# A change to a kernel

A Trainium2 kernel in Tile. Each change is traced through the code before it is run; then its result is given, and at the end why.

## The inputs

From the reference program:

~~~python
D_MODEL = 1024
BATCH = 1
SEQ = 1024
DEPTH = 1
DEC_BATCH = 8
DEC_SEQ = 4
PAST_LEN = 4096
PAGE_SIZE = 128
HEAD_DIM = 128
SWA_GROUPS = ((128, 1), (512, 4), (2048, 16))
N_SWA = 3
SWA_HEADS = 4
SWA_BAND = 128
GLA_HEADS = 4
GLA_DK = 64
GLA_DV = 128
GLA_RANK = 16
GLA_TAU = 16.0
GLA_CHUNK = 64
MEM_LEN = 256
MEM_HEADS = 4
BRANCH_W = 512
N_BRANCH = 3
D_FF = 2816
ROPE_THETA = 10000.0
EPS = 1e-6
NEG = -1e30
SPLIT_SIZES = (3 * N_SWA * SWA_HEADS * HEAD_DIM,
               GLA_HEADS * GLA_DK,
               GLA_HEADS * GLA_DK,
               GLA_HEADS * GLA_DV,
               GLA_HEADS * GLA_DV,
               GLA_RANK,
               MEM_HEADS * HEAD_DIM)
SPLIT_POINTS = tuple(sum(SPLIT_SIZES[:i + 1]) for i in range(len(SPLIT_SIZES) - 1))
D_IN = sum(SPLIT_SIZES)
kernel_name = 'hybrid_dilated_gla_memory_decode_step'
~~~

The reference program's inputs, by name, type and shape:

~~~text
x_prompt: float32 [1, 1024, 1024]
x_sample: float32 [8, 4, 1024]
mem_prompt: float32 [1, 256, 1024]
cache_swa0: float32 [1, 8, 128, 2, 4, 128]
cache_swa1: float32 [1, 8, 512, 2, 4, 128]
cache_swa2: float32 [1, 8, 2048, 2, 4, 128]
cache_mem_kv: float32 [1, 8, 256, 2, 4, 128]
state_gla: float32 [1, 8, 4, 64, 128]
g_ffn1: float32 [1, 1024]
w_ffn1_in: float32 [1, 1024, 5632]
w_ffn1_out: float32 [1, 2816, 1024]
g_mix: float32 [1, 1024]
w_in: float32 [1, 1024, 6672]
w_gla_a2: float32 [1, 16, 256]
b_gla_a: float32 [1, 256]
g_gla_out: float32 [1, 128]
w_gate: float32 [1, 1024, 3072]
w_branch: float32 [1, 3, 512, 1024]
w_out: float32 [1, 1024, 1024]
g_mem: float32 [1, 1024]
w_mem_kv: float32 [1, 1024, 1024]
g_ffn2: float32 [1, 1024]
w_ffn2_in: float32 [1, 1024, 5632]
w_ffn2_out: float32 [1, 2816, 1024]
g_final: float32 [1024]
~~~

## The kernel

This version passes the check below. Parts that the changes do not touch are left out, as marked.

~~~python
import math
from collections import deque
from contextlib import ExitStack
import numpy as np
import concourse.bass as bass
import concourse.tile as tile
from concourse import mybir
from concourse.masks import make_identity
F32 = mybir.dt.float32
F32R = mybir.dt.float32r
U8 = mybir.dt.uint8
I32 = mybir.dt.int32
# ... lines 13 to 17 left out
D = 1024
KD = D // 128
# ... lines 20 to 23 left out
T = SEQ + NS
NC = 3
C = T // NC
DFF = 2816
NF = DFF // 128
E = 128
H = 4
G = 3
DK = 64
CH = 64
NB = SEQ // 128
# ... lines 35 to 39 left out
RES = (1, 4, 8)
COL_Q, COL_K, COL_V = 0, G * H * E, 2 * G * H * E
COL_GQ = 3 * G * H * E
COL_GK = COL_GQ + H * DK
COL_GV = COL_GK + H * DK
COL_GR = COL_GV + H * E
COL_GA = COL_GR + H * E
COL_MQ = COL_GA + 16
HC = T // 4
KH = KD // 2
HID_BLOCKS = (4, 4, 4, 4, 3, 3)
NSLAB = 34
QUOTA = (1, 1, 1, 1)
WBUFS = (2, 2, 2)
def cs(c, nch=NC):
    return slice(c * (T // nch), (c + 1) * (T // nch))
def pieces(n):
    return ((0, 0, 128), (128, 0, 128), (n - 128, 384 - n, 128))
class Core:
    def __init__(self, tc, ctx, A, O):
        self.tc, self.nc, self.A, self.O = tc, tc.nc, A, O
        nc = self.nc
        self.cp = ctx.enter_context(tc.tile_pool(name="consts", bufs=1))
        self.wp = ctx.enter_context(tc.tile_pool(name="weights", bufs=2))
        self.tp = ctx.enter_context(tc.tile_pool(name="temps", bufs=2))
        self.sp = ctx.enter_context(tc.tile_pool(name="slabs", bufs=NSLAB))
        self.pp = ctx.enter_context(tc.tile_pool(name="psum", bufs=4, space=PSUM))
        self.dp = ctx.enter_context(tc.tile_pool(name="scratch", bufs=1, space=DRAM))
# ... lines 68 to 78 left out
        self.streams = [deque() for _ in QUOTA]
        self.later = deque()
    def tick(self):
        for q, s in zip(QUOTA, self.streams):
            for _ in range(q):
                while s:
# ... lines 85 to 89 left out
    def step(self):
        while self.later:
            try:
                next(self.later[0])
                return
            except StopIteration:
                self.later.popleft()
    def finish(self):
        while self.later:
            self.step()
    def flush(self):
        while any(self.streams):
            self.tick()
    def gains(self, names):
        nc = self.nc
        n = sum(self.A[x].shape[1] // 128 for x in names)
        rows = self.cp.tile([n, 128], F32, name="gain_rows")
        cols = self.cp.tile([128, n], F32, name="gain_cols")
        out, i = [], 0
        for x in names:
            m = self.A[x].shape[1] // 128
            nc.scalar.dma_start(rows[i:i + m], self.A[x].rearrange("o (k p) -> (o k) p", p=128))
            out.append(cols[:, i:i + m])
            i += m
        ps = self.aux()[:, :n]
        nc.tensor.transpose(ps, rows, self.ident[:n, :n])
        nc.vector.tensor_copy(cols, ps)
        return out
    def const(self, name, shape, dt=F32):
        t = self.cp.tile(list(shape), dt, name=name)
        self.nc.sync.dma_start(t, self.A[name])
        return t
    def slab(self, name, dt=F32):
        return self.sp.tile([128, T], dt, tag="s", bufs=NSLAB, name=name)
    def t352(self, name):
        return self.tp.tile([128, C], F32, tag="t352", bufs=7, name=name)
    def t264(self, name):
        return self.tp.tile([128, HC], F32, tag="t352", bufs=7, name=name)
# ... lines 128 to 131 left out
    def acc(self):
        return self.pp.tile([128, 512], F32, tag="acc", bufs=4, name="acc")
    def aux(self):
        return self.pp.tile([128, 512], F32, tag="aux", bufs=4, name="aux")
    def raw_weights(self, src, kt, cols):
        raw = self.wp.tile([128, 1024], F32, tag="raw", bufs=WBUFS[0], name="raw")
        self.nc.sync.dma_start(raw[:, :kt * cols].rearrange("p (k c) -> p k c", k=kt), src)
        return raw
    def weights(self, src, kt, cols, slabs=False, raw=None):
        nc = self.nc
        n = kt * cols
        raw = raw or self.raw_weights(src, kt, cols)
        if slabs:
            hi, lo = self.slab("swh", F32R), self.slab("swl", F32R)
        else:
            hi = self.wp.tile([128, 1024], F32R, tag="whi", bufs=WBUFS[1], name="whi")
            lo = self.wp.tile([128, 1024], F32R, tag="wlo", bufs=WBUFS[2], name="wlo")
        nc.scalar.copy(hi[:, :n], raw[:, :n])
        nc.vector.tensor_sub(lo[:, :n], raw[:, :n], hi[:, :n].bitcast(F32))
        hv = hi[:, :n].rearrange("p (k c) -> p k c", k=kt)
        lv = lo[:, :n].rearrange("p (k c) -> p k c", k=kt)
        return [hv[:, i] for i in range(kt)], [lv[:, i] for i in range(kt)]
    def product(self, ps, w, x, first=True, last=True, more=False):
        (wh, wl), (xh, xl) = w, x
        n = len(wh)
        mm = self.nc.tensor.matmul
        for k in range(n):
            mm(ps, wh[k], xh[k], start=first and k == 0, stop=False, skip_group_check=more)
            mm(ps, wh[k], xl[k], start=False, stop=False, skip_group_check=more)
            mm(ps, wl[k], xh[k], start=False, stop=last and k == n - 1, skip_group_check=more)
    def split(self, hi, lo, x, lo_eng=None):
        self.nc.scalar.copy(hi, x)
        (lo_eng or self.nc.gpsimd).tensor_sub(lo, x, hi.bitcast(F32))
# ... lines 165 to 175 left out
    def squares(self, ssq, hv, first):
        nc = self.nc
        if first:
            nc.scalar.activation(ssq, hv, AF.Square)
        else:
            sq = self.tp.tile([128, C], F32, tag="sq", bufs=2, name="sq")[:, :hv.shape[1]]
            nc.scalar.activation(sq, hv, AF.Square)
            nc.gpsimd.tensor_add(ssq, ssq, sq)
    def new_ssq(self, n=C):
        return self.tp.tile([128, C], F32, tag="ssq", bufs=2, name="ssq")[:, :n]
    def rsqrt(self, ssq):
        nc = self.nc
        n = ssq.shape[1]
        y, t = (self.small(f"rq{i}", n) for i in "yt")
        nc.vector.tensor_scalar(t, ssq, 1.0 / D, EPS, op0=ALU.mult, op1=ALU.add)
        nc.gpsimd.tensor_tensor(y, t, self.half.to_broadcast([128, n]), op=ALU.pow)
        return y
    def token_ssq(self, ssq):
        ps = self.aux()[:, :3]
        for i, (t, _, _) in enumerate(pieces(ssq.shape[1])):
            self.nc.tensor.matmul(ps[:, i:i + 1], ssq[:, t:t + 128], self.ones, start=True, stop=True)
        return ps
    def spread(self, parts):
        ps = self.aux()
        at = 0
# ... lines 201 to 206 left out
    def normed(self, h, c, r, g, x):
        nc = self.nc
        for k in range(KD):
            xn = self.t512("xn")[:, :C]
            nc.vector.scalar_tensor_tensor(xn, h[k][:, cs(c)], g[:, k:k + 1], r, op0=ALU.mult, op1=ALU.mult)
            self.split(x[0][k][:, cs(c)], x[1][k][:, cs(c)], xn, nc.vector if k % 2 else nc.gpsimd)
    def norm_steps(self, ssq, then):
        yield
        yield
        yield
        with self.tc.high_priority():
            y = self.rsqrt(self.token_ssq(ssq))
        yield
        yield
        yield
        with self.tc.high_priority():
            r = self.spread([(y[:, i:i + 1], a, b) for i, (_, a, b) in enumerate(pieces(ssq.shape[1]))])
        then(r)
    def pair(self, name, n=KD):
        hi = [self.slab(f"{name}h{i}", F32R) for i in range(n)]
        lo = [self.slab(f"{name}l{i}", F32R) for i in range(n)]
        return hi, lo
def norm_after(k, h, g, x):
    def start(c):
        ssq = k.new_ssq()
        def feature(n):
            k.squares(ssq, h[n][:, cs(c)], n == 0)
            if n == KD - 1:
                if not x:
                    x.append(k.pair("x"))
                k.later.append(k.norm_steps(ssq, lambda r: k.normed(h, c, r, g, x[0])))
        return feature
    return start
def chunk(x, c, nch=NC):
    return [v[:, cs(c, nch)] for v in x[0]], [v[:, cs(c, nch)] for v in x[1]]
class Forms:
    def __init__(self, k):
        self.k = k
        self.three = [[None] * KH, [None] * KH]
        self.last = [[None] * (KH // 2), [None] * (KH // 2)]
        self.normed = [None] * 4
        self.column = {}
    def chunk(self, c, h, r, g, in_place):
# ... lines 250 to 262 stand in the diff
                if i % 2 == 0:
                    self.last[p][i // 2] = k.slab("xs3", F32R)
                js = 5, 6
            else:
                self.three[p][i] = [k.slab("xs0", F32R)]
                js = 0, 1
            for j, kk in zip(js, (i, i + KH)):
                k.split(*self.at(p, i, j), x[kk], nc.gpsimd if kk < KH else nc.vector)
        self.normed[c] = x
    def at(self, p, i, j):
        if j == 6:
            two = self.last[p][i // 2][:, i % 2 * 2 * HC:(i % 2 + 1) * 2 * HC]
            return two[:, :HC], two[:, HC:]
        t = self.three[p][i][{0: 0, 1: 0, 4: 1, 5: 1, 2: 2, 3: 2}[j]]
        n = j % 2 * HC
        return t[:, n:n + HC], t[:, 2 * HC + n:3 * HC + n]
    def sums(self, p):
        k, nc = self.k, self.k.nc
        first, x = self.normed[2 * p:2 * p + 2]
        n = 2 * HC
        for i in range(KH):
            x11, x21, x12, x22 = first[i], first[i + KH], x[i], x[i + KH]
            a = k.slab("xt")
            t2, t1, t3, t4 = (a[:, j * HC:(j + 1) * HC] for j in range(4))
            nc.gpsimd.tensor_sub(t1, x12, x11)
            nc.gpsimd.tensor_sub(t3, x22, x12)
            nc.vector.tensor_sub(t2, x22, t1)
            nc.vector.tensor_sub(t4, x21, t2)
            self.three[p][i].append(k.slab("xs1", F32R))
            s = self.three[p][i][1:]
            k.split(s[1][:, :n], s[1][:, n:], a[:, :n], nc.vector)
            k.split(s[0][:, :n], s[0][:, n:], a[:, n:], nc.gpsimd)
            yield
        self.normed[2 * p:2 * p + 2] = None, None
    def plain(self, c):
        p, js = c // 2, (5, 6) if c % 2 else (0, 1)
        return [[self.at(p, i, j)[part] for j in js for i in range(KH)] for part in range(2)]
    def form(self, p, j):
        return [[self.at(p, i, j)[part] for i in range(KH)] for part in range(2)]
def weight_forms(k, a, b):
    nc = k.nc
    n = KH * 128
    a1, a2, b1, b2 = a[:, :n], a[:, n:2 * n], b[:, :n], b[:, n:2 * n]
    s1, s2, s3, s4 = (k.t512(f"ws{i}") for i in range(1, 5))
    nc.gpsimd.tensor_add(s1, b1, b2)
    nc.gpsimd.tensor_sub(s2, s1, a1)
    nc.gpsimd.tensor_sub(s3, a1, b1)
    nc.gpsimd.tensor_sub(s4, a2, s2)
    out = []
    for i, x in enumerate((a1, a2, s2, s1, s3, b2, s4)):
        if i in (0, 2):
            t = k.wp.tile([128, 1024], F32R, tag="whi", bufs=WBUFS[1], name="whi")
        elif i in (1, 3):
            t = k.wp.tile([128, 1024], F32R, tag="wlo", bufs=WBUFS[2], name="wlo")
        else:
            t = k.slab("swf", F32R)
        k.split(t[:, :n], t[:, n:2 * n], x, nc.vector)
        out.append([[t[:, o + j * 128:o + (j + 1) * 128] for j in range(KH)] for o in (0, n)])
    return out
def pair_products(k, w, x, done, apart=False):
    nc = k.nc
    one, three = [None, None], [None, None]
    keep = [{}, {}]
    def copy(p, name):
        t = keep[p][name] = k.t264(name)
        nc.scalar.copy(t, one[p])
    for n in range(14):
        j, p = (n % 7, n // 7) if apart else (n // 2, n % 2)
        if apart and n in (0, 7):
            while x.normed[2 * p] is not None and k.later:
                k.step()
        if j == 0:
            one[p] = k.acc()[:, :HC]
        if j == 3:
            three[p] = k.acc()[:, :HC]
        ps = k.aux()[:, :HC] if j == 1 else three[p] if j in (3, 6) else one[p]
        k.product(ps, w[j], x.form(p, j), first=j in (0, 1, 3), more=j in (2, 4, 5, 6))
        if j == 0:
            copy(p, "p1")
        elif j == 1:
            done("a1", p, ps, keep[p]["p1"])
        elif j == 2:
            copy(p, "u2")
        elif j == 4:
            copy(p, "u3")
            done("b2", p, three[p], keep[p]["u3"])
        elif j == 5:
            done("b1", p, ps, None)
# ... lines 351 to 374 stand in the diff
    for i in which:
        n = 128 if i < NB else NS
        xt = k.slab("xt")[:n, :D]
        src = k.A["x_prompt"][0, i * 128:(i + 1) * 128] if i < NB else k.A["x_sample"].rearrange("b t d -> (b t) d")
# ... lines 379 to 385 stand in the diff
    nc.gpsimd.memset(sq, 0.0)
    for i in at:
        xt, n, c = rows[i], rows[i].shape[0], i - at[0]
        half = xt[:, :512]
        nc.scalar.activation(k.t512("xjunk")[:n], half, AF.Square, accum_out=sq[:n, c:c + 1])
        half = xt[:, 512:]
        nc.vector.tensor_tensor_reduce(k.t512("xjunk")[:n], half, half, 1.0, 0.0, ALU.mult, ALU.add,
                                       sq[:n, 5 + c:6 + c])
    sq2 = k.small("xsq2", 5)
    with k.tc.high_priority():
        nc.vector.tensor_add(sq2, sq[:, 0:5], sq[:, 5:10])
        y = k.rsqrt(sq2)
    for i in at:
        x.column[i] = y[:rows[i].shape[0], i - at[0]:i - at[0] + 1]
    for at0, at1 in ((0, 4), (4, 5)) if p == 0 else ((5, 8), (8, 9)):
        for f in range(KD):
            ps = k.aux() if f % 2 else k.acc()
            w = 0
            for i in range(at0, at1):
# ... lines 405 to 415 stand in the diff
        t0, t1 = c * HC, (c + 1) * HC
# ... lines 417 to 424 stand in the diff
        k.nc.sync.dma_start(xt[i], k.A["mem_prompt"][0, i * 128:(i + 1) * 128])
    return xt
def mem_kv(k, xt, g, ktd, vd):
    nc, A = k.nc, k.A
    out = k.O["mem_kv_prompt"][0, 0]
    for _ in range(8):
        yield
# ... lines 432 to 441 left out
    for _ in range(4):
# ... lines 443 to 445 left out
    for f in range(0, KD, 2):
        ps = k.aux().rearrange("p (k t) -> p k t", k=2)
# ... lines 448 to 450 left out
        xn = k.t512("mxn").rearrange("p (k t) -> p k t", k=2)
        for j in range(2):
            nc.vector.tensor_scalar(xn[:, j], ps[:, j], g[:, f + j:f + j + 1], None, op0=ALU.mult)
        k.split(hi[f // 4][:, f % 4:f % 4 + 2], lo[f // 4][:, f % 4:f % 4 + 2], xn, nc.vector)
        yield
    xh = [hi[f // 4][:, f % 4] for f in range(KD)]
    xl = [lo[f // 4][:, f % 4] for f in range(KD)]
# ... lines 458 to 464 stand in the diff
        kt = k.t352("mkt")[:, :MEM]
        nc.scalar.copy(kt, ps)
        nc.sync.dma_start(ktd[h * E:(h + 1) * E], kt)
        yield
        pt = k.aux()
        for i in range(2):
            nc.tensor.transpose(pt[:, i * 128:(i + 1) * 128], kt[:, i * 128:(i + 1) * 128], k.ident)
        for i in range(2):
            nc.vector.tensor_copy(ktok[i][:, h * E:(h + 1) * E], pt[:, i * 128:(i + 1) * 128])
    for i in range(2):
# ... lines 475 to 481 stand in the diff
            k.product(pv[i], ([x[:, t] for x in xh[f:f + 2]], [x[:, t] for x in xl[f:f + 2]]), (wh, wl),
                      first=f == 0, last=f == KD - 2)
    for i in range(2):
        v = k.t512("mv")
        nc.scalar.copy(v, pv[i])
        nc.sync.dma_start(vd[i * 128:(i + 1) * 128], v)
        nc.sync.dma_start(out[i * 128:(i + 1) * 128, 1].rearrange("t h e -> t (h e)"), v)
def norm_forms_after(k, h, g, x, hd):
    def start(c):
        ssq = k.new_ssq(HC)
        def feature(n):
            hv = h[n][:, cs(c, 4)]
            with k.tc.high_priority():
# ... lines 495 to 501 stand in the diff
    nc = k.nc
    nk = len(kidx)
    sub = ([x[0][i] for i in kidx], [x[1][i] for i in kidx])
    def evac(ps, n, c):
        hv = h[n][:, cs(c, nch)]
        nc.vector.scalar_tensor_tensor(hv, ps, scale, hv, op0=ALU.mult, op1=ALU.add)
    if after_chunk is None:
        for n in range(KD):
            w = k.weights(wview[:, kidx[0]:kidx[0] + nk, n * 128:(n + 1) * 128], nk, 128)
            for c in range(NC):
                ps = k.acc()[:, :T // nch]
                k.product(ps, w, chunk(sub, c, nch))
                evac(ps, n, c)
                k.step()
        return
    ws = [k.weights(wview[:, i:i + 1, :], 1, D, slabs=j < 2) for j, i in enumerate(kidx)]
    told = deque()
    for c in range(nch):
        after = after_chunk(c)
        for n in range(KD):
            ps = k.acc()[:, :T // nch]
            col = slice(n * 128, (n + 1) * 128)
            k.product(ps, ([w[0][0][:, col] for w in ws], [w[1][0][:, col] for w in ws]), chunk(sub, c, nch))
            evac(ps, n, c)
            told.append((after, n))
            if len(told) > lag:
                f, m = told.popleft()
                f(m)
            k.step()
    for f, m in told:
        f(m)
def ffn_view(w_in, j):
    wi = w_in.rearrange("(k p) f -> p k f", p=128)
    return [wi[:, :, o + j * 128:o + (j + 1) * 128] for o in (0, DFF)]
def ffn(k, x, w_in, w_out, hd, h, after_chunk, first=None, filler=None, lag=0):
# ... lines 537 to 549 stand in the diff
                nc.sync.dma_start(hidd[j * 128:(j + 1) * 128, cs(2 * p + c, 4)], t)
            if add is not None:
                nc.vector.tensor_add(add, ps, add)
            if what[0] == "a":
                nc.scalar.activation(add, add, AF.Silu)
                silu[p][what] = add
            if what == "b2":
                second[p] = add
            elif what == "b1":
                s = silu[p]["a1"]
                nc.vector.tensor_mul(s, ps, s)
                store(s, 0)
# ... lines 562 to 568 stand in the diff
    for b, blk in enumerate(blocks):
        hid = ({}, {})
        for j in blk:
            raw = k.slab("hraw")
            nc.sync.dma_start(raw, hidd[j * 128:(j + 1) * 128])
            hid[0][j], hid[1][j] = k.slab("hh", F32R), k.slab("hl", F32R)
            k.split(hid[0][j], hid[1][j], raw, nc.vector if j % 2 else nc.gpsimd)
        if b == 0:
            for i in range(KD):
                nc.sync.dma_start(h[i], hd[i * 128:(i + 1) * 128])
        if b == 0 and filler:
            k.later.append(filler())
        if b < len(blocks) - 1:
            out_product(k, hid, blk, wo, h, 0.5)
        else:
            k.finish()
            out_product(k, hid, blk, wo, h, 0.5, after_chunk=after_chunk, lag=lag)
class Mix:
    def __init__(self, k, u, od, ktd, vd, g_gla):
        self.gv = g_gla
        self.k, self.nc, self.u, self.od, self.ktd, self.vd = k, k.nc, u, od, ktd, vd
        self.wi = k.A["w_in"][0].rearrange("(k p) f -> p k f", p=128)
    def proj(self, *parts):
        k = self.k
        ws = [k.weights(self.wi[:, :, col:col + n], KD, n, slabs=i > 0) for i, (col, n, _) in enumerate(parts)]
        for c in range(NC):
            for w, (col, n, evac) in zip(ws, parts):
                k.tick()
                ps = k.acc()[:n, :C]
                k.product(ps, w, chunk(self.u, c))
                evac(ps, c)
    def copy_to(self, s):
        return lambda ps, c: self.nc.scalar.copy(s[:, cs(c)], ps)
# ... lines 602 to 605 left out
    def gla_begin(self):
# ... lines 607 to 614 left out
        self.a2 = k.cp.tile([65, H * DK], F32, name="a2")
# ... lines 616 to 621 left out
        raw = k.raw_weights(self.wi[:, :, COL_GA:COL_GA + 16], KD, 16)
        rv = raw[:, :KD * 16].rearrange("p (k c) -> p k c", k=KD)
        ghl = k.wp.tile([128, 1024], F32R, tag="whi", bufs=WBUFS[1], name="whi")
        gw = ghl[:, :KD * 64].rearrange("p (k c) -> p k c", k=KD)
        nc.gpsimd.memset(ghl[:, :KD * 64].bitcast(F32), 0.0)
        nc.scalar.copy(gw[:, :, :16], rv)
        nc.vector.tensor_sub(gw[:, :, 32:48], rv, gw[:, :, :16].bitcast(F32))
        qk = [k.slab("gq"), k.slab("gk"), k.slab("gvt")]
        ws = [k.weights(self.wi[:, :, col:col + 128], KD, 128, slabs=i > 0)
              for i, col in enumerate((COL_GQ, COL_GK, COL_GV))]
        for c in range(NC):
            ps = k.acc()[:64, :C]
            x = [v for pair in zip(*chunk(self.u, c)) for v in pair]
            for i, v in enumerate(x):
                nc.tensor.matmul(ps, gw[:, i // 2], v, start=i == 0, stop=i == 2 * KD - 1)
            nc.scalar.copy(ga[:64, cs(c)], ps)
            k.step()
            for w, t in zip(ws, qk):
                ps = k.acc()[:, :C]
                k.product(ps, w, chunk(self.u, c))
                self.copy_to(t)(ps, c)
                k.step()
# ... lines 644 to 646 left out
    def log_alpha(self, dst, ps):
        nc = self.nc
        p, n = dst.shape
# ... lines 650 to 653 left out
        nc.vector.scalar_tensor_tensor(dst, ps, 0.0, t, op0=ALU.min, op1=ALU.subtract)
    def gla_proj(self, hp, qk=None):
        q, kk, *v = qk or [self.proj_copy(col + hp * 128, 128, "gqk") for col in (COL_GQ, COL_GK)]
        v += [self.proj_copy(COL_GV + (2 * hp + i) * E, E, "gvt") for i in range(len(v), 2)]
        return q, kk, v
    def gla(self, hp, q, kk, v, on):
# ... lines 660 to 675 left out
        ps = k.aux()[:NS, :128]
# ... lines 677 to 682 left out
        def decays(ps, cols, t):
# ... lines 684 to 693 left out
            nc.gpsimd.tensor_mul(ke[:, cols], kk[:, cols], ke[:, cols])
            nc.vector.tensor_mul(kd[:, cols], kk[:, cols], kd[:, cols])
# ... lines 696 to 703 left out
        ps = k.aux()[:, :NS]
        nc.tensor.matmul(ps, la_s, self.tri_s, start=True, stop=True)
# ... lines 706 to 712 left out
        def to_tokens(dst, src, quad):
            ps = k.aux()
            for j in range(4):
                i = quad * 4 + j
                nc.tensor.transpose(ps[:, j * 128:(j + 1) * 128], src[:, i * 128:(i + 1) * 128], k.ident)
            nc.scalar.copy(dst[:, quads[quad]], ps)
# ... lines 719 to 728 left out
        for c8 in range(2):
            ps2 = [k.aux(), k.aux()]
            for j in range(4):
                tt = slice((c8 * 4 + j) * 128, (c8 * 4 + j + 1) * 128)
                for half in range(2):
                    rows = slice(half * 64, half * 64 + 64)
                    for i in range(2):
                        f = slice(tt.start + i * 64, tt.start + (i + 1) * 64)
                        nc.tensor.matmul(ps2[half][i * 64:(i + 1) * 64, j * 128:(j + 1) * 128], kdt[rows, f],
                                         vt[i][rows, tt], start=True, stop=True)
# ... lines 739 to 750 left out
        def square(o):
# ... lines 752 to 756 left out
            two = k.slab("osqs", F32R)
            hi, lo = two[:, :n], two[:, 512:512 + n]
            k.split(hi, lo, sq)
# ... lines 760 to 803 left out
        ps = k.aux()[:NS, :384]
# ... lines 805 to 808 left out
        nc.scalar.copy(tok, ps)
# ... lines 810 to 813 left out
        for i in range(2):
# ... lines 815 to 820 left out
            atts.append(att)
# ... lines 822 to 835 left out
        for i in range(2):
# ... lines 837 to 842 left out
            os.append((o, square(o)))
# ... lines 844 to 846 left out
    def gla_gate(self, h, on):
        k, nc = self.k, self.nc
        def evac(ps, c):
            s = k.t352("sr")
            nc.scalar.activation(s, ps, AF.Silu)
            nc.vector.tensor_mul(on[:, cs(c)], on[:, cs(c)], s)
        self.proj((COL_GR + h * E, E, evac))
        nc.sync.dma_start(self.od[1][h * E:(h + 1) * E], on)
    def transposed(self, parts, eng):
        k, nc = self.k, self.nc
        ps = k.aux()
# ... lines 858 to 861 left out
        if eng is nc.scalar:
            nc.scalar.copy(pt[:, :n], ps[:, :n])
# ... lines 864 to 866 left out
    def mem_proj(self, h, mqd):
# ... lines 868 to 870 left out
        def sample_queries():
# ... lines 872 to 875 left out
            nc.scalar.copy(t, ps)
            nc.sync.dma_start(self.mqt[h], t)
        k.streams[3].append(sample_queries())
    def mem_head(self, h, mqd):
# ... lines 880 to 882 left out
        nc.sync.dma_start(kv[:, MEM:].rearrange("p (j e) -> p j e", j=2), self.vd.rearrange("(j p) (h e) -> p h j e", p=128, h=H)[:, h])
# ... lines 884 to 888 left out
        k.split(kvh, kvl, kv, nc.vector)
        qs = k.slab("mqs", F32R)
        def queries(t):
            q = qs[:, t % 512 * 2:t % 512 * 2 + 512]
            k.split(q[:, :256], q[:, 256:], qo[:, t:t + 256], nc.vector)
        queries(0)
        yield
        def scores(t):
# ... lines 897 to 905 left out
            p = k.t512("mp").rearrange("p (j m) -> p j m", j=2)
# ... lines 907 to 924 left out
        for i in range(5):
# ... lines 926 to 930 left out
            if pt is not None:
# ... lines 932 to 934 left out
                if i % 2 == 0:
                    half = slice((i // 2 - 1) * 512, (i // 2) * 512)
                    nc.scalar.copy(qo[:, half], po)
                    nc.sync.dma_start(self.od[2][h * E:(h + 1) * E, half], qo[:, half])
                yield
            if i < 4:
# ... lines 941 to 943 left out
                two = k.slab("mpt", F32R)
                pt = two[:, :512], two[:, 512:1024]
                k.split(*pt, ps, nc.vector)
# ... lines 947 to 969 left out
        ps = k.aux()[:NS, :MEM]
# ... lines 971 to 976 left out
        nc.scalar.activation(p, ps, AF.Exp, bias=mx[:NS], scale=SCALE, accum_out=l[:NS])
# ... lines 978 to 986 left out
        ps = k.aux()[:, :2 * NS].rearrange("p (m r) -> p m r", m=2)
# ... lines 988 to 1007 left out
        ps = k.aux()[:, :2 * 128]
# ... lines 1009 to 1029 left out
    def rope(self, g, dst, smp):
# ... lines 1031 to 1033 left out
        def evac(ps, c):
            t1, t2 = k.t352("rp1"), k.t352("rp2")
            cos, sin = self.cos[:, cs(c)], self.sin[:, cs(c)]
            nc.vector.tensor_mul(t1, ps, cos)
# ... lines 1038 to 1042 left out
            nc.gpsimd.tensor_add(pv[:, :, m0:m0 + n // r], view(t1), view(t2))
            if n < C:
                nc.gpsimd.tensor_add(smp, t1[:, n:C], t2[:, n:C])
        return evac
    def swa_unit(self, h, g):
        k, nc = self.k, self.nc
        u = (g * H + h) * E
        q, kk, v = k.slab("q"), k.slab("k"), k.slab("v")
        smp = k.tp.tile([128, 2 * NS], F32, tag="smp", bufs=8, name="smp")
        self.proj((COL_Q + u, E, self.rope(g, q, smp[:, 0:NS])))
        self.proj((COL_K + u, E, self.rope(g, kk, smp[:, NS:2 * NS])))
        self.proj((COL_V + u, E, self.copy_to(v)))
        return q, kk, v, smp
    def blocks(self, g):
# ... lines 1057 to 1061 left out
    def swa_unit_attention(self, h, g, head, q, kk, v, smp):
        k, nc = self.k, self.nc
        qp, kp = self.permuted(q, g), self.permuted(kk, g)
# ... lines 1065 to 1069 left out
        blk = self.blocks(g)
        own = self.band[:, 128:] if g < 2 else self.band2
        before = {0: 1, 1: 4, 2: 0}[g]
        P = {}
        def scores(quad):
            pq = k.slab("pq")
            for pr in range(2):
                ps = k.aux()
                two = []
                for j, (col, rr, m, prev) in enumerate(blk[quad * 4 + pr * 2:quad * 4 + pr * 2 + 2]):
# ... lines 1080 to 1084 left out
                    two.append((s, col, prev))
                for s, col, prev in two:
# ... lines 1087 to 1095 left out
        def values_to_tokens(quad):
# ... lines 1097 to 1102 left out
            nc.scalar.copy(vt[:, quad * 512:quad * 512 + 512], ps)
        def transposes(quad):
            ent = []
            for col, rr, m, prev in blk[quad * 4:quad * 4 + 4]:
                if prev:
                    ent.append((col, P[col][:, :128], col - before))
                ent.append((col, P[col][:, -128:] if prev else P[col], col))
            out = []
            for e0 in range(0, len(ent), 4):
                part = ent[e0:e0 + 4]
                pt = self.transposed([p for _, p, _ in part], nc.vector if e0 else nc.scalar)
                out += [(c, pt[i], vb) for i, (c, _, vb) in enumerate(part)]
            return out
        def values(quad, ent):
# ... lines 1117 to 1128 left out
            nc.scalar.copy(ov, pv)
        out = k.O[f"swa{g}_prompt"][0, 0]
        if g == 0:
            rows = lambda kv, i0, n: out[:, kv, h].unsqueeze(1)
            runs = [(7, 1)]
        elif g == 1:
            rows = lambda kv, i0, n: out[:, kv, h].rearrange("(m r) e -> m r e", r=4)
            runs = [(4, 4)]
        else:
            rows = lambda kv, i0, n: out[:, kv, h].rearrange("(m r) e -> m r e", r=8)[:, i0:i0 + n]
# ... lines 1139 to 1142 left out
        def keys_out(i0, n):
# ... lines 1144 to 1147 left out
            nc.scalar.copy(kt, ps[:, :n * 128])
            nc.sync.dma_start(rows(0, i0, n), kt.rearrange("p (i e) -> p i e", e=E))
# ... lines 1150 to 1163 left out
        for i0, n in runs:
            nc.sync.dma_start(rows(1, i0, n), vt3[:, i0:i0 + n])
# ... lines 1166 to 1168 left out
        ps = k.aux()[:NS, :384]
# ... lines 1170 to 1172 left out
        nc.scalar.copy(tok, ps)
# ... lines 1174 to 1180 left out
        k.streams[1].append(self.swa_sample_scores(h, g, head))
        if g == G - 1:
            k.streams[3].append(self.swa_combine(h, head))
# ... lines 1184 to 1186 left out
    def swa_sample_scores(self, h, g, head):
        k, nc = self.k, self.nc
        src = self.sqt[h * G + g]
        def load(b):
            s = k.slab("kq")[:, :2 * DT * E].rearrange("p (x t e) -> p x t e", x=2, t=DT)
            nc.sync.dma_start(s[:, 0], src[b * DT:(b + 1) * DT].partition_broadcast(128))
# ... lines 1193 to 1210 left out
        if g == G - 1:
            k.streams[3].append(self.swa_sample(h, head))
    def swa_sample(self, h, head):
# ... lines 1214 to 1230 left out
        ps = k.aux()[:, :6 * NS]
# ... lines 1232 to 1270 left out
        nc.scalar.copy(row, po)
        yield
        yield
        ps = k.aux()[:, :128]
# ... lines 1275 to 1278 left out
    def swa_combine(self, h, head):
# ... lines 1280 to 1307 left out
        for half in range(2):
# ... lines 1309 to 1311 left out
            for g in range(G):
                cb.append(k.t512("cb"))
# ... lines 1314 to 1321 left out
    def run(self):
        k = self.k
        mqd = k.dp.tile([H * E, T], F32, name="mqd")
        self.mqt = k.dp.tile([H, NS, E], F32, name="mqt")
        self.sqt = k.dp.tile([H * G, NS, E], F32, name="sqt")
        qk = self.gla_begin()
        on = []
        k.streams[0].append(self.gla(0, *self.gla_proj(0, qk), on))
# ... lines 1330 to 1333 left out
        k.streams[0].append(self.gla(1, *z, on))
# ... lines 1335 to 1339 left out
        for h in range(H):
            head = {"sc": k.tp.tile([128, G, NS], F32, tag="ssc", bufs=2, name="ssc")}
            for g in range(G):
                z = self.swa_unit(h, g)
                k.streams[0].append(self.swa_unit_attention(h, g, head, *z))
                if h == 0 and g < 2:
                    self.gla_gate(2 + g, on[2 + g])
                if g == 0:
                    k.streams[2].append(self.mem_head(h, mqd))
                    k.streams[2].append(self.mem_sample(h))
def gated_branches(k, u, od, order):
# ... lines 1351 to 1353 left out
    def load(n, some):
        raw = [k.slab("oraw") for _ in some]
        for r, kk in zip(raw, some):
            nc.sync.dma_start(r, od[n][kk * 128:(kk + 1) * 128])
        return raw
    raw = load(order[0], range(2))
    for i, n in enumerate(order):
        oh, ol = k.pair("o", H)
        raw += load(n, range(2, H))
        for kk in range(H):
            k.split(oh[kk], ol[kk], raw[kk], nc.vector if kk % 2 else nc.gpsimd)
        wb = k.A["w_branch"][0, n].rearrange("(k p) f -> p k f", p=128)
        for t in range(KD):
            if i == 0:
                out[t] = k.slab("merged")
            if t == KD - 2 and i + 1 < len(order):
                if i == 0:
                    k.flush()
                raw = load(order[i + 1], range(2))
            w1 = k.weights(wg[:, :, n * D + t * 128:n * D + (t + 1) * 128], KD, 128)
            w2 = k.weights(wb[:, :, t * 128:(t + 1) * 128], H, 128)
            def gate(c):
                k.tick()
                pg = k.acc()[:, :C]
                k.product(pg, w1, chunk(u, c))
# ... lines 1379 to 1381 left out
            ahead = [gate(c) for c in range(NC)] if t == 0 else None
            for c in range(NC):
                s = ahead[c] if ahead else gate(c)
                pb = k.acc()[:, :C]
                k.product(pb, w2, chunk((oh, ol), c))
                ov = out[t][:, cs(c)]
# ... lines 1388 to 1393 left out
def store_y(k, h, c, g_rows):
    nc = k.nc
    ps = {}
    if c == 0:
        g_rows.append(k.slab("g_rows")[:, :D])
        nc.sync.dma_start(g_rows[0], k.A["g_final"][0].partition_broadcast(128))
    def feature(f):
        half = f // 4
        if f % 4 == 0:
            for i in range(3):
                ps[half, i] = k.aux() if half == 0 or i == 0 else k.acc()
# ... lines 1405 to 1438 left out
def build(ctx, tc, A, O, dbg=None, stop=None):
    k = Core(tc, ctx, A, O)
    nc = k.nc
    ktd = k.dp.tile([H * E, MEM], F32, name="ktd")
    vd = k.dp.tile([MEM, H * E], F32, name="vd")
    od = [k.dp.tile([H * E, T], F32, name=f"od{n}") for n in range(3)]
    hd = [k.dp.tile([D, T], F32, name=f"hd{i}") for i in range(3)]
# ... lines 1446 to 1464 stand in the diff
    ffn(k, x, A["w_ffn1_in"][0], A["w_ffn1_out"][0], hd[0], h, after, raw0,
        lambda: mem_kv(k, mem_rows(k), g_mem, ktd, vd))
    store_h(1, h)
    Mix(k, u[0], od, ktd, vd, g_gla).run()
    m = gated_branches(k, u[0], od, (1, 2, 0))
    assert not any(k.streams)
    if stop == 2:
        for n in range(3):
            nc.sync.dma_start(dbg["o"][n], od[n])
# ... lines 1474 to 1490 stand in the diff
    half = E // 2
    inv = (10000.0 ** (-np.arange(half) / half)).astype(np.float32)
    pos = np.concatenate([np.arange(SEQ), np.tile(PAST + np.arange(DT), DB)]).astype(np.float32)
    ang = (inv[:, None] * pos[None, :]).astype(np.float32).astype(np.float64)
    cos, sin = np.cos(ang).astype(np.float32), np.sin(ang).astype(np.float32)
    i = np.arange(128)
    low = np.where(i[None, :] <= i[:, None], 0.0, NEG)
# ... lines 1498 to 1502 left out
    same = b[:, None] == b[None, :]
# ... lines 1504 to 1518 left out
_INS = ["x_prompt", "x_sample", "mem_prompt", "cache_swa0", "cache_swa1", "cache_swa2", "cache_mem_kv", "state_gla",
        "g_ffn1", "w_ffn1_in", "w_ffn1_out", "g_mix", "w_in", "w_gla_a2", "b_gla_a", "g_gla_out", "w_gate", "w_branch",
        "w_out", "g_mem", "w_mem_kv", "g_ffn2", "w_ffn2_in", "w_ffn2_out", "g_final"]
_OUTS = [("y_prompt", (1, SEQ, D)), ("y_sample", (DB, DT, D)),
         ("swa0_prompt", (1, 1, 128, 2, H, E)), ("swa1_prompt", (1, 1, 512, 2, H, E)),
         ("swa2_prompt", (1, 1, 1024, 2, H, E)), ("mem_kv_prompt", (1, 1, MEM, 2, H, E)),
         ("gla_prompt", (1, 1, H, DK, E)), ("swa0_sample", (1, DB, DT, 2, H, E)),
         ("swa1_sample", (1, DB, DT, 2, H, E)), ("swa2_sample", (1, DB, DT, 2, H, E)),
         ("gla_sample", (1, DB, H, DK, E))]
# ... lines 1528 to 1532 left out
def kernel(**inputs):
    import concourse.bacc as bacc
    from concourse.bass_utils import run_bass_kernel_spmd
    arrays = host_arrays(inputs)
    nc = bacc.Bacc("TRN2", target_bir_lowering=False, num_devices=1)
    A = {n[3:]: nc.dram_tensor(n, a.shape, mybir.dt.from_np(a.dtype), kind="ExternalInput").ap()
# ... lines 1539 to 1545 left out
    return tuple(r.results[0][f"out_{n}"] for n, _ in _OUTS)
~~~

## The check

Each version is built for the chip and then run in the instruction-level simulator with its race detector on. The run must end, and the outputs must be finite and agree with the reference within bounds. A version can fail by a data race, a semaphore race, a deadlock, NaN or inf, wrong values, a read of memory that it has not written, or a refusal by the build. The simulator fills memory that was never written with NaN and refuses most reads of bytes that still belong to an earlier tile. Tile gives a tile its slot at its first write; tiles of one tag take their slots in the order in which the code first writes them, while other ready work may be reordered; a deadlock over slots is found when the kernel is built.

## Change 1, to the kernel above

~~~diff
--- before.py
+++ after.py
@@ -250,13 +250,13 @@
         k, nc = self.k, self.k.nc
         p, second = c // 2, c % 2
         if in_place:
-            x = [h[kk][:, cs(c, 4)] for kk in range(KD)]
+            x = h
         else:
             two = [k.slab("xn"), k.slab("xn")]
             x = [two[kk % KH // 2][:, (kk % 2 * 2 + kk // KH) * HC:(kk % 2 * 2 + kk // KH + 1) * HC] for kk in range(KD)]
         for i in range(KH):
             for kk in (i, i + KH):
-                nc.vector.scalar_tensor_tensor(x[kk], h[kk][:, cs(c, 4)], g[:, kk:kk + 1], r,
+                nc.vector.scalar_tensor_tensor(x[kk], h[kk], g[:, kk:kk + 1], r,
                                                op0=ALU.mult, op1=ALU.mult)
             if second:
                 self.three[p][i].append(k.slab("xs2", F32R))
@@ -351,24 +351,30 @@
         elif j == 6:
             done("a2", p, ps, keep[p]["u2"])
         k.step()
-def plain_products(k, ws, x, store):
+def plain_products(k, weights, x, store):
     nc = k.nc
-    silu = {}
-    for i, c in ((0, 0), (1, 0), (0, 1), (1, 1), (0, 2), (0, 3), (1, 2), (1, 3)):
-        while x.normed[c] is None and k.later:
-            k.step()
-        ps = k.acc()[:, :HC]
-        k.product(ps, ws[i], x.plain(c))
-        if i == 0:
-            silu[c] = k.t264("silu")
-            nc.scalar.activation(silu[c], ps, AF.Silu)
-        else:
-            nc.vector.tensor_mul(silu[c], ps, silu[c])
-            store(silu[c], c)
-        if (i, c) in ((1, 1), (1, 3)):
-            k.later.append(x.sums(c // 2))
-        k.step()
-        k.step()
+    ws, silu = {}, {}
+    for p in range(2):
+        for u in range(2):
+            for c in (2 * p, 2 * p + 1):
+                while x.normed[c] is None and k.later:
+                    k.step()
+                for i in range(2):
+                    if p == 0 and c == 0:
+                        ws[u, i] = weights(u, i)
+                    ps = k.acc()[:, :HC]
+                    k.product(ps, ws[u, i], x.plain(c))
+                    if i == 0:
+                        s = k.t264("silu")
+                        nc.scalar.activation(s, ps, AF.Silu)
+                    else:
+                        nc.vector.tensor_mul(s, ps, s)
+                        store(u, s, c)
+                    if (u, c, i) in ((1, 1, 1), (1, 3, 1)):
+                        k.later.append(x.sums(p))
+                    k.step()
+                    if p == 0:
+                        k.step()
 def x_rows(k, which):
     nc = k.nc
     out = []
@@ -379,7 +385,7 @@
         nc.sync.dma_start(xt, src)
         out.append(xt)
     return out
-def x_features(k, rows, h, g, x, p):
+def x_features(k, rows, h, g, x, p, hd):
     nc = k.nc
     at = range(0, 5) if p == 0 else range(5, NB + 1)
     sq = k.small("xsq", 10)
@@ -405,11 +411,15 @@
                 n = rows[i].shape[0]
                 nc.tensor.transpose(ps[:, w:w + n], rows[i][:, f * 128:(f + 1) * 128], k.ident[:n, :n])
                 w += n
-            dst = h[f][:, at0 * 128:at0 * 128 + w]
-            if f % 2:
-                nc.vector.tensor_copy(dst, ps[:, :w])
-            else:
-                nc.scalar.copy(dst, ps[:, :w])
+            t0, t1 = at0 * 128, at0 * 128 + w
+            for q in range(2):
+                a, b = max(t0, 2 * q * HC), min(t1, 2 * (q + 1) * HC)
+                if a < b:
+                    dst, src = h[q][f][:, a - 2 * q * HC:b - 2 * q * HC], ps[:, a - t0:b - t0]
+                    if f % 2:
+                        nc.vector.tensor_copy(dst, src)
+                    else:
+                        nc.scalar.copy(dst, src)
             if f % 4 == 3:
                 yield
     for c in (2 * p, 2 * p + 1):
@@ -417,8 +427,10 @@
         with k.tc.high_priority():
             r = k.spread([(x.column[i], max(t0 - i * 128, 0), min(t1 - i * 128, rows[i].shape[0]))
                           for i in range(t0 // 128, (t1 - 1) // 128 + 1)])
-        x.chunk(c, h, r, g, False)
-        yield
+        x.chunk(c, [v[:, c % 2 * HC:(c % 2 + 1) * HC] for v in h[p]], r, g, False)
+        yield
+    for f in range(KD):
+        nc.sync.dma_start(hd[f * 128:(f + 1) * 128, cs(p, 2)], h[p][f])
 def mem_rows(k):
     xt = [k.slab("mem")[:, :D] for i in range(2)]
     for i in range(2):
@@ -458,7 +470,8 @@
     wv = A["w_mem_kv"][0].rearrange("(k p) c -> p k c", p=128)
     ktok = [k.slab(f"mktok{i}") for i in range(2)]
     for h in range(H):
-        w = k.weights(wv[:, :, h * E:(h + 1) * E], KD, E)
+        w = k.weights(wv[:, :, h * E:(h + 1) * E], KD, E, slabs=True)
+        yield
         yield
         ps = k.acc()[:, :MEM]
         k.product(ps, w, (xh, xl))
@@ -475,7 +488,8 @@
         nc.sync.dma_start(out[i * 128:(i + 1) * 128, 0].rearrange("t h e -> t (h e)"), ktok[i][:, :H * E])
     pv = [k.acc(), k.acc()]
     for f in range(0, KD, 2):
-        wh, wl = k.weights(wv[:, f:f + 2, H * E:], 2, H * E)
+        wh, wl = k.weights(wv[:, f:f + 2, H * E:], 2, H * E, slabs=True)
+        yield
         yield
         for i in range(2):
             t = slice(i * 128, (i + 1) * 128)
@@ -495,7 +509,7 @@
                 k.nc.sync.dma_start(hd[n * 128:(n + 1) * 128, cs(c, 4)], hv)
             k.squares(ssq, hv, n == 0)
             if n == KD - 1:
-                k.later.append(k.norm_steps(ssq, lambda r: x.chunk(c, h, r, g, True)))
+                k.later.append(k.norm_steps(ssq, lambda r: x.chunk(c, [v[:, cs(c, 4)] for v in h], r, g, True)))
         return feature
     return start
 def out_product(k, x, kidx, wview, h, scale, after_chunk=None, nch=NC, lag=0):
@@ -537,13 +551,15 @@
     nc = k.nc
     wo = w_out.rearrange("(k p) f -> p k f", p=128)
     hidd = k.dp.tile([DFF, T], F32, tag="hidd", bufs=2, name="hidd")
+    def plain_weights(u, i):
+        return k.weights(ffn_view(w_in, u)[i], KD, 128, slabs=u == (1 if first else 0),
+                         raw=first[i] if first and u == 0 else None)
+    plain_products(k, plain_weights, x,
+                   lambda u, t, c: nc.sync.dma_start(hidd[u * 128:(u + 1) * 128, cs(c, 4)], t))
     for j in range(NF):
-        raw = first if first and j == 0 else [k.raw_weights(v, KD, 128) for v in ffn_view(w_in, j)]
-        if j == 0:
-            plain_products(k, [k.weights(None, KD, 128, raw=r) for r in raw], x,
-                           lambda t, c: nc.sync.dma_start(hidd[:128, cs(c, 4)], t))
+        if j < 2:
             continue
-        w = weight_forms(k, *raw)
+        w = weight_forms(k, *[k.raw_weights(v, KD, 128) for v in ffn_view(w_in, j)])
         silu, second = [{}, {}], [None, None]
         def done(what, p, ps, add):
             def store(t, c):
@@ -562,7 +578,7 @@
             elif what == "a2":
                 nc.gpsimd.tensor_mul(add, second[p], add)
                 store(add, 1)
-        pair_products(k, w, x, done, j == 1)
+        pair_products(k, w, x, done, j == 2)
     k.finish()
     blocks = [list(range(sum(HID_BLOCKS[:i]), sum(HID_BLOCKS[:i + 1]))) for i in range(len(HID_BLOCKS))]
     h += [k.slab(f"h{i}") for i in range(KD)]
@@ -1446,19 +1462,16 @@
     def store_h(n, h):
         for i in range(KD):
             nc.sync.dma_start(hd[n][i * 128:(i + 1) * 128], h[i])
-    h = [k.slab(f"x{i}") for i in range(KD)]
+    two = [[k.slab("x") for _ in range(KH)] for _ in range(2)]
+    h0 = [[two[p][f // 2][:, f % 2 * 2 * HC:(f % 2 + 1) * 2 * HC] for f in range(KD)] for p in range(2)]
     rows = x_rows(k, range(5))
     raw0 = [k.raw_weights(v, KD, 128) for v in ffn_view(A["w_ffn1_in"][0], 0)]
     rows += x_rows(k, range(5, NB + 1))
     g_ffn1, g_mix, g_ffn2, g_mem, g_gla = k.gains(("g_ffn1", "g_mix", "g_ffn2", "g_mem", "g_gla_out"))
     x = Forms(k)
-    for _ in x_features(k, rows, h, g_ffn1, x, 0):
+    for _ in x_features(k, rows, h0, g_ffn1, x, 0, hd[0]):
         pass
-    def second():
-        yield from x_features(k, rows, h0, g_ffn1, x, 1)
-        store_h(0, h0)
-    h0 = h
-    k.later.append(second())
+    k.later.append(x_features(k, rows, h0, g_ffn1, x, 1, hd[0]))
     u, h = [], []
     def after(c):
         return norm_after(k, h, g_mix, u)(c)
@@ -1474,17 +1487,29 @@
         for i in range(KD):
             nc.sync.dma_start(dbg["m"][i * 128:(i + 1) * 128], m[i])
         return
-    mp = k.pair("m")
-    for c in range(NC):
+    mp = [[k.slab("mp", F32R) for i in range(KD)] for _ in range(2)]
+    n = 2 * HC
+    for p in range(2):
         for i in range(KD):
-            k.split(mp[0][i][:, cs(c)], mp[1][i][:, cs(c)], m[i][:, cs(c)])
+            k.split(mp[p][i][:, :n], mp[p][i][:, n:], m[i][:, cs(p, 2)], nc.vector if i % 2 else nc.gpsimd)
     h2 = [k.slab(f"r{i}") for i in range(KD)]
     for i in range(KD):
         nc.sync.dma_start(h2[i], hd[1][i * 128:(i + 1) * 128])
     wo = A["w_out"][0].rearrange("(k p) f -> p k f", p=128)
-    out_product(k, mp, list(range(KD - 3)), wo, h2, 1.0)
     x2 = Forms(k)
-    out_product(k, mp, [KD - 3, KD - 2, KD - 1], wo, h2, 1.0, after_chunk=norm_forms_after(k, h2, g_ffn2, x2, hd[2]), nch=4)
+    norm = norm_forms_after(k, h2, g_ffn2, x2, hd[2])
+    for p in range(2):
+        after = [norm(2 * p + c) for c in range(2)]
+        for f in range(KD):
+            w = k.weights(wo[:, :, f * 128:(f + 1) * 128], KD, 128)
+            for c in range(2):
+                ps = k.acc()[:, :HC]
+                k.product(ps, w, ([v[:, c * HC:(c + 1) * HC] for v in mp[p]],
+                                  [v[:, n + c * HC:n + (c + 1) * HC] for v in mp[p]]))
+                hv = h2[f][:, cs(2 * p + c, 4)]
+                nc.vector.tensor_add(hv, ps, hv)
+                after[c](f)
+                k.step()
     g_rows, h3 = [], []
     ffn(k, x2, A["w_ffn2_in"][0], A["w_ffn2_out"][0], hd[2], h3, lambda c: store_y(k, h3, c, g_rows), lag=2)
 def shape_constants():
~~~

### Trace

1. Hunks in diff order.
 - `Forms.chunk` takes pre-sliced `h`; for `in_place` the normed list is `h` itself.
 - `plain_products` now handles hidden blocks u=0 and 1 over half p, takes a `weights` callback, and makes two `k.step()` calls per product for p=0 but one for p=1.
 - `x_features` writes `h[q][f]` halves in "x" slabs, splits each PSUM copy at token 528, and stores `hd` itself.
 - `mem_kv` weights move to slabs with an extra `yield`.
 - `norm_forms_after` passes slices.
 - `ffn` skips `j < 2`, puts one pair of plain weights in slabs, and moves `apart` to j == 2.
 - `build` makes 8 "x" slabs in halves, 16 "mp" slabs (hi and lo of one half side by side), and runs the output product per half with `after[c](f)`.
 Constants: T=1056, HC=264, KH=4, slab = 1056 columns, `NSLAB = 34`.

2. Does `x_features` cover every column? With p=0, the group (0,4) has t0=0, t1=512: q=0 takes 0..512, and q=1 gives a=528 > b=512, which is skipped. The group (4,5) has 512..640: q=0 takes 512..528 and q=1 takes 528..640, source columns 16..128. With p=1 the groups are 640..1024 and 1024..1056, both in q=1. Chunks 0 and 1 read h[0] 0..528, written by then; chunks 2 and 3 read h[1], complete after p=1. The store `cs(p, 2)` is 528 wide, as is `h[p][f]`. Each slab holds two features of 528 = 1056 columns. Coverage holds.

3. Do `sums` overwrite plain data too early? `sums` splits into `s[0]`, the xs2 slab that holds plain j=5. For p=0 it is appended at (u,c,i) = (1,1,1), after both u have multiplied chunks 0 and 1; for p=1 at (1,3,1). Values stay right. `store(u, s, c)` fills rows u*128 of `hidd` for all four chunks, so rows 0..255 are written although the loop skips j=0,1.

4. Output product operands: `v[:, c*HC:(c+1)*HC]` is the hi part and `v[:, n+c*HC:...]` with n=528 the lo part, ending at 1056 for c=1. Both were written by `k.split` on SBUF operands, GpSimd or Vector. `tensor_add(hv, ps, hv)` has one PSUM input on VectorE, which the Trainium skill's "PSUM — Partial Sum Buffer" allows (at most one tensor input from PSUM). Legal.

5. The tag "ssq" has two bufs. After p=0 two are live; p=1 f=0 c=0 writes the third before `token_ssq` of the first, which comes in the fourth call of `norm_steps`. Is that a cycle? The first needs only its squares, a PE matmul and an aux bank; nothing there waits for the third. The fourth waits for the token matmul of the second, whose squares are also complete. The "sq" temporaries that pile up feed only the third and fourth. Ready work may pass, so no cycle is closed by these lines.

6. `mem_kv`: live slabs in code order during a middle block are h 8, hid 8, mem and its forms about 6, ktok 2, one weight pair 2: about 26. Before the last block `k.finish()` runs. No shortage.

7. Slabs in ffn1, the not-in-place case. Per half: xs0 4, xs2 4, xs3 2, xn 4 = 14. Both halves 28, with h0[1] 4 = 32; chunk 3 comes at the sixth step, before the u=1 weights. Then h0[1] is freed and 4 weight slabs make 32. `sums(0)` i=0: xt 33, xs1 34, xt freed 33. i=1: xt 34, then the subs finish the reads of `two[0]` in both chunks, freeing 2, so xs1 fits at 33. It passes this point.

8. Slabs in ffn2, in place. h2 is 8 and stays live until `sums(1)` reads each pair. Forms for four chunks are 20, total 28; u=0 weights add 4 = 32. `sums(0)` i=1 may need a 35th, but the weights are freed by plain products of chunk 3, which do not need `sums(0)`. That one resolves itself.

9. How far has `sums(1)` run when `weight_forms` for j=2 is reached? `norm_steps` takes 7 calls. In p=1 of the output product c0 and c1 finish by call 13; c2 gets calls 1 and 2 at f=7. In plain p=0 the first seven products give 14 steps: c2 ends at step 5, c3 at step 11, and three are idle. At (1,1,1) `sums(0)` is appended and two steps run i=0, i=1. In p=1 each product gives one step: i=2, i=3, exhaustion, then idle. At (1,3,1) `k.later.append(x.sums(p))` runs, then one `k.step()`: `sums(1)` i=0 only.

10. Live slabs at that place: half 0 has xs0 4 + xs2 4 + xs1 4 + xs3 2 = 14. Half 1 has xs0 4 + xs2 4 + xs3 2 + one xs1 = 11. h2: indices 0 and 4 are released, 6 remain. Sum 31. The u=0 weights are gone, and so is "mp". `weight_forms` then writes three "swf" slabs for i=4,5,6: 34, the whole pool.

11. Next in `pair_products(..., apart)`: `x.normed[0]` is already None, so no stepping precedes n=0. The following `k.step()` enters `sums(1)` i=1, whose first write `nc.gpsimd.tensor_sub(t1, x12, x11)` needs an "xt" slab, the 35th. Can any of the 34 be released first?
 - h2[1] and h2[5] need the subs that write this xt; h2[2], [3], [6], [7] need later trips.
 - The swf slabs feed j=4,5,6 for p=1 too, and `x.form(1, j)` needs `sums(1)` complete.
 - The forms of both halves serve every later block up to 21.
 None can. Slots go in first-write order and swf comes before this xt, so reordering other work does not help.

12. Cross-check against the version before. There the last product made two steps after the append, so `sums(1)` had done i=0 and 1: 14 + 12 + 4 = 30, swf 33, xt 34, then the subs free two and xs1 fits. It fits exactly in 34, so the count agrees with `NSLAB`. The step guarded by `if p == 0` is the missing one. In ffn1 the same place holds 25 + 4 xn + 3 = 32, so xt fits.

13. Forecast: values, shapes and coverage trace clean; the ssq order is only a mild doubt. The slab cycle in the second ffn holds on every schedule: 31 + 3 + 1 against 34 slots, a slot deadlock that the build would report.

Verdict before the run: it deadlocks (chance of passing: 10 in 100).

### Result

The version deadlocked.

~~~text
DeadlockException: Deadlock detected!
Tile xt_23205 (needed by I-23206, InstTensorTensor from kernel.py::287) is waiting for a slot of tag 's' of pool 'slabs' (bufs=34); all of that tag's slots are held by r1_21419, r2_21420, r3_21421, r5_21423, r6_21424, r7_21425, swf_23181, swf_23184, swf_23187, xs0_22140, xs0_22147, xs0_22154, xs0_22161, xs0_22676, xs0_22683, xs0_22690, xs0_22697, xs1_22896, xs1_22906, xs1_22943, xs1_22980, xs1_23152, xs2_22378, xs2_22386, xs2_22393, xs2_22401, xs2_22809, xs2_22817, xs2_22824, xs2_22832, xs3_22379, xs3_22394, xs3_22810, xs3_22825.
Tile whi_23442 (needed by I-23443, InstTensorCopy from kernel.py::163) is waiting for a slot of tag 'whi' (without tag= or offset=, a tile's tag is its name) of pool 'weights' (bufs=2); all of that tag's slots are held by whi_23175, whi_23436.
Tile wlo_23445 (needed by I-23446, InstTensorCopy from kernel.py::163) is waiting for a slot of tag 'wlo' (without tag= or offset=, a tile's tag is its name) of pool 'weights' (bufs=2); all of that tag's slots are held by wlo_23178, wlo_23439.
Tile raw_23663 (needed by I-23664, InstDMACopy from kernel.py::138) is waiting for a slot of tag 'raw' (without tag= or offset=, a tile's tag is its name) of pool 'weights' (bufs=2); all of that tag's slots are held by raw_23426, raw_23661.
If the tiles on a line above must be live at the same time, raise bufs= for their tag or give some of them another tag.
  line 1566, in kernel: with tile.TileContext(nc, schedule_with_timeline_sim=True) as tc:
~~~

## Trying a fix

Steps 9 to 12 found it. xt_23205, wanted by the subtraction at line 287, is the 35th slab: r1 and r5 still live, three swf, one half-1 xs1 (xs1_23152). The repair must restore the second `k.step()` after each `p == 1` product, so `sums(1)` runs i=1 before swf.

~~~diff
--- before.py
+++ after.py
@@ -374,6 +374,5 @@
                         k.later.append(x.sums(p))
                     k.step()
-                    if p == 0:
-                        k.step()
+                    k.step()
 def x_rows(k, which):
     nc = k.nc
~~~

After `sums(1)` i=0 there are 31 slabs; i=1 adds xt, frees r1 and r5, adds xs1 and leaves 30. Three swf make 33, and i=2 fits its xt at 34 before freeing r2 and r6. In ffn1 the doubled steps peak at 34 in `sums(0)` i=3, where xn slabs free. The earlier i=2 request in ffn2 waits only for plain weights. A later fault that the deadlock hid is the main risk. Chance of passing: 82 in 100.

The patched version passed the check.

The pass bears out that the 34 slots suffice once `sums(1)` i=1 precedes the `swf` slabs; the patched version was not run on a chip. The patch cures the fault. "must restore the second `k.step()` after each `p == 1` product" is false: by the slab count only the one after `(1, 3, 1)` is needed, and one more step just before `weight_forms` at j == 2 would serve too; neither was run. The change's single-step pacing in p=1 is given up. The message lists the 34 holders at the deadlock; the other slab counts were not measured.

## Why change 1 failed

The deciding rule is that tiles of a tag take their slots at first write, in the order in which the code writes them; the section on the check states it. Before the change, `plain_products` made two steps after the last product, so `sums(1)` had released four parts of the normalised input before the `swf` slabs were written.

On a chip. The build stops while the instructions are being ordered, so no program exists and nothing reaches a chip.

The trace in hindsight. The forecast was right. Steps 9 to 11 decided it.

Step 11 is false in one clause: the swf slabs feed "j=4,5,6 for p=1 too, and `x.form(1, j)` needs `sums(1)` complete". For j=6 the form reads `self.last`, the `xs3` slabs, which `sums` never writes. The finding stands, because the j=4 and j=5 forms and the `three[1]` sum opened at j=3 do need `sums(1)`. Step 4 is false in a detail: `k.split` writes the hi part with `self.nc.scalar.copy(hi, x)`, so only the lo part is written by GpSimd or Vector; its finding that the operands are legal stands.

Step 6's "about 26" rested partly on left-out lines. The patched version shows no failure from the `ssq` doubt of step 5 or the `mem_kv` slabs of step 6.

To carry over. When a change alters how many `k.step()` calls precede a burst of slab allocations, count how many generator trips are done by then, and where the burst stays live until later trips are done, check that the live slabs plus the burst still leave a slot for the next trip's temporary, when the instructions that write it do the last reads that free others.
